# A change to a kernel

A Trainium2 kernel in raw Bass. Each change is traced through the code before it is run; then its result is given, and at the end why.

## The inputs

From the reference program:

~~~python
D_MODEL = 1024
BATCH = 1
SEQ = 256
DEPTH = 2
MLA_HEADS = 16
MLA_NOPE_DIM = 64
MLA_ROPE_DIM = 32
MLA_QK_DIM = MLA_NOPE_DIM + MLA_ROPE_DIM
MLA_V_DIM = 64
MLA_Q_RANK = 768
MLA_KV_RANK = 256
ROPE_THETA = 10000.0
Q_BLOCK = 128
LRU_WIDTH = 1024
LRU_BLOCKS = 4
LRU_BLOCK_W = LRU_WIDTH // LRU_BLOCKS
CONV_WIDTH = 4
LRU_C = 8.0
SWA_HEADS = 16
SWA_KV_HEADS = 2
SWA_GROUP = SWA_HEADS // SWA_KV_HEADS
SWA_HEAD_DIM = 64
WINDOW = 128
N_BRANCH = 3
D_FF = 4 * D_MODEL
EPS = 1e-6
IN_SIZES = (MLA_Q_RANK, MLA_KV_RANK, MLA_ROPE_DIM, LRU_WIDTH, LRU_WIDTH,
            SWA_HEADS * SWA_HEAD_DIM, SWA_KV_HEADS * SWA_HEAD_DIM, SWA_KV_HEADS * SWA_HEAD_DIM,
            N_BRANCH * D_MODEL)
D_IN = sum(IN_SIZES)
kernel_name = "hybrid_mla_rglru_swa_gated_block"
~~~

The reference program's inputs, by name, type and shape:

~~~text
x: float32 [1, 256, 1024]
norm1: float32 [2, 1024]
w_in: float32 [2, 1024, 7456]
mla_q_a_norm: float32 [2, 768]
mla_kv_a_norm: float32 [2, 256]
w_uq: float32 [2, 768, 1536]
w_ukv: float32 [2, 256, 2048]
mla_q_norm: float32 [2, 96]
mla_k_norm: float32 [2, 96]
conv_w: float32 [2, 4, 1024]
conv_b: float32 [2, 1024]
w_rg_a: float32 [2, 4, 256, 256]
b_rg_a: float32 [2, 1024]
w_rg_x: float32 [2, 4, 256, 256]
b_rg_x: float32 [2, 1024]
lru_lambda: float32 [2, 1024]
swa_q_norm: float32 [2, 64]
swa_k_norm: float32 [2, 64]
swa_sinks: float32 [2, 16]
w_branch: float32 [2, 3, 1024, 1024]
w_out: float32 [2, 1024, 1024]
norm2: float32 [2, 1024]
w_ff1: float32 [2, 1024, 4096]
w_ff2: float32 [2, 4096, 1024]
~~~

## The kernel

This version passes the check below. Parts that the changes do not touch are left out, as marked.

~~~python
from contextlib import ExitStack
import concourse.bass as bass
from concourse import mybir
F32 = mybir.dt.float32
F32R = mybir.dt.float32r
ACT = mybir.ActivationFunctionType
ALU = mybir.AluOpType
AX = mybir.AxisListType
P = 128
DEPTH = 2
D = 1024
SEQ = 256
DC = D // P
HEADS = 16
# ... lines 15 to 18 left out
RING = 3
UNIT = 16 * P
U_CQ, U_CKV, U_KK, U_LX, U_SQ, U_SV, U_RA, U_RX, U_LG = 0, 3, 4, 5, 9, 13, 14, 15, 16
U_UQ, U_UK, U_UV, U_GB, U_BB, U_GC, U_GA, U_BC, U_BA = 20, 28, 29, 30, 34, 38, 42, 46, 50
U_OUT, U_FF, UNITS = 54, 58, 90
UQ_COLS, SV_COLS = 12 * P, 8 * P
# ... lines 25 to 34 stand in the diff
               ("bra", 8), ("brx", 8), ("lam", 8), ("g2", 8), ("sink", 16))
PCOL, NPAR = {}, 0
# ... lines 37 to 43 stand in the diff
        self.sem, self.per, self.credit = sem, per_layer, credit
    def at(self, layer, n):
        return layer * self.per + (self.credit + n)
def trunk(nc, x_in, stream, params, cs_tab, mats, masks, out):
    with ExitStack() as ctx:
        def sb(name, shape, dt=F32):
            return ctx.enter_context(nc.sbuf_tensor(name, shape, dt))
        def sig(name, per, credit=0):
            return Signal(ctx.enter_context(nc.semaphore(name)), per, credit)
        raw = sb("raw", [P, RING, UNIT])
        whi = sb("whi", [P, RING, UNIT], F32R)
        wlo = sb("wlo", [P, RING, UNIT], F32R)
        xT = sb("xT", [P, DC, SEQ])
        H_hi, H_lo = sb("H_hi", [P, DC, SEQ], F32R), sb("H_lo", [P, DC, SEQ], F32R)
        Y_hi, Y_lo = sb("Y_hi", [P, DC, SEQ], F32R), sb("Y_lo", [P, DC, SEQ], F32R)
        Z_hi, Z_lo = sb("Z_hi", [P, DC, SEQ], F32R), sb("Z_lo", [P, DC, SEQ], F32R)
        QA = sb("QA", [P, HEADS, SEQ])
        XR = sb("XR", [P, DC, SEQ + 4])
        AB = sb("AB", [P, HEADS, SEQ])
        XC = sb("XC", [P, DC, SEQ])
        SQ = sb("SQ", [P, DC, SEQ])
        KK = sb("KK", [P, 2, SEQ])
        SV = sb("SV", [P, 2, P])
        sq_t = sb("sq_t", [P, 2, 512])
        sd = sb("sd", [P, 2, 512])
        shift = sb("shift", [P, SEQ])
        S = sb("S", [P, 2, 2, 384])
        PT = sb("PT", [P, 2, 2, 384])
        pl = sb("pl", [P, NPAR])
        par = sb("par", [P, DEPTH, NPAR])
        cs = sb("cs", [P, 3, SEQ])
        csg = sb("csg", [P, 2, SEQ])
        mat = sb("mat", [P, 8, P])
        mask = sb("mask", [P, 5 * P])
        zero = sb("zero", [P, P], F32R)
        eps = sb("eps", [P, 1])
        hb = sb("hb", [P, 2, DC])
        sp = sb("sp", [P, DEPTH, DC])
        mark = sb("mark", [P, 4])
        ls = sb("ls", [P, 2, DC])
# ... lines 84 to 90 stand in the diff
        def pc(name, i=0, n=1):
            return pl[:, PCOL[name] + i:PCOL[name] + i + n]
        acc = ctx.enter_context(nc.psum_tensor("acc", [P, 3, 512], F32))
        big = ctx.enter_context(nc.psum_tensor("big", [P, 4, 512], F32))
        po = ctx.enter_context(nc.psum_tensor("po", [P, 512], F32))
# ... lines 96 to 100 left out
        evacuated = [sig(f"evacuated{b}", FILLS // 2, 1) for b in range(2)]
        const_in = sig("const_in", 0)
        setup = sig("setup", 0)
# ... lines 104 to 109 stand in the diff
        xn_ready = sig("xn_ready", 8)
        lat_ready = sig("lat_ready", 4)
        h_hi, h_lo = sig("h_hi", 8), sig("h_lo", 8)
# ... lines 113 to 115 left out
        rope_in = sig("rope_in", 9)
        rope_shifted = sig("rope_shifted", 9)
        roped = sig("roped", 9, 1)
        lru_exp = sig("lru_exp", 2)
        lru_term = sig("lru_term", 1)
        lru_root = sig("lru_root", 1)
# ... lines 122 to 131 stand in the diff
        exped = sig("exped", 16)
        probs_ready = sig("probs_ready", 16, 2)
# ... lines 134 to 142 left out
        dve_chain = sig("dve_chain", DVE_CHAIN)
# ... lines 144 to 155 left out
        def filled(l, t):
            s, n = ends[t]
            return s.sem, s.at(l, n)
        def read_out(l, t):
            s = evacuated[t % 2]
            return s.sem, s.at(l, t // 2 + 1)
        block = ctx.enter_context(nc.Block())
        @block.sync
        def _(sp_):
            sp_.dma_start(xT[:, :, :], x_in).then_inc(const_in.sem, 16)
            sp_.dma_start(par[:, :, :], params).then_inc(const_in.sem, 16)
            for s in range(RING):
                sp_.dma_start(raw[:, s, :], stream[s, :, :]).then_inc(raw_in[s].sem, 16)
                if s == 0:
                    sp_.dma_start(mat[:, :, :], mats).then_inc(const_in.sem, 16)
# ... lines 171 to 181 left out
        def _(act):
            sc = nc.scalar
            def split_hi(l, u, cols=UNIT, it=0, slot=None):
# ... lines 185 to 187 left out
                sc.activation(whi[:, s, 0:cols], raw[:, s, 0:cols], ACT.Copy).then_inc(hi_ready.sem, 1)
            def bank(t):
                return acc[:, t % 2, :]
            def two(ap):
                return ap.rearrange("p c t -> p (c t)")
            def evac_copy(l, t, dst, func=ACT.Copy, **kw):
                act.wait_ge(*filled(l, t))
                sc.activation(dst, bank(t), func, **kw).then_inc(evacuated[t % 2].sem, 1)
            def evac_conv(l, g):
                t = T_LX + g
                act.wait_ge(*filled(l, t))
                sc.activation(XR[:, 2 * g:2 * g + 2, 3:259], bank(t), ACT.Copy)
                for h in range(2):
                    c = 2 * g + h
# ... lines 202 to 213 stand in the diff
                sc.activation(sd[:, e % 2, 0:n], acc[:, 2, 0:n], ACT.Sqrt, bias=eps[:, 0:1])\
                  .then_inc(root_done.sem, 1)
            def hi_pair(l, dst, g, src, ready, n, done, **kw):
                act.wait_ge(ready.sem, ready.at(l, n))
                sc.activation(dst[:, 2 * g:2 * g + 2, :], src, ACT.Copy, **kw).then_inc(done.sem, 1)
            def shift_rows(l, r, lo_src, hi_src):
                act.wait_ge(rope_in.sem, rope_in.at(l, r + 1))
# ... lines 221 to 242 stand in the diff
                act.wait_ge(probs_ready.sem, probs_ready.at(l, i - 1))
                for j in range(2):
                    sc.activation(S[:, b, j, 0:128], S[:, b, j, 0:128], ACT.Exp,
                                  bias=nm[:, b, 2 * j:2 * j + 1], accum_out=rs[:, b, 2 * j:2 * j + 1])
                    last = sc.activation(S[:, b, j, 128:384], S[:, b, j, 128:384], ACT.Exp,
                                         bias=nm[:, b, 2 * j + 1:2 * j + 2],
                                         accum_out=rs[:, b, 2 * j + 1:2 * j + 2])
                if kind:
                    act.wait_ge(sink_in.sem, sink_in.at(l, i + 1))
                    last = sc.activation(se[:, b, :], se[:, b, :], ACT.Exp)
                last.then_inc(exped.sem, 1)
            def turn_out(l, i):
# ... lines 255 to 258 left out
                sc.activation(PT[:, b, :, :], big[:, 2:4, 0:384], ACT.Copy).then_inc(pt_ready.sem, 1)
            def o_out(l, i):
                act.wait_ge(o_done.sem, o_done.at(l, i + 1))
                dst = (Y_hi if i < 8 else Z_hi)[:, i % 8, :]
                sc.activation(dst, po[:, 0:SEQ], ACT.Copy).then_inc(o_hi.sem, 1)
# ... lines 264 to 268 left out
            sc.activation(spt[:, 1, :], spt[:, 0, :], ACT.Exp, scale=-1.0).then_inc(abs_lam.sem, 1)
            act.wait_ge(setup.sem, 1)
            with act.Fori(0, DEPTH) as l:
                for g in range(4):
                    act.wait_ge(x_ready.sem, x_ready.at(l, g - 3))
                    sc.activation(QA[:, 8 + 2 * g:10 + 2 * g, :], xT[:, 2 * g:2 * g + 2, :], ACT.Square)\
                      .then_inc(x_squared.sem, 1)
                split_hi(l, 0)
                root(l, E_N1, SEQ)
                for g in range(4):
                    hi_pair(l, H_hi, g, XR[:, 2 * g:2 * g + 2, 3:259], xn_ready, g + 1, h_hi)
                    if g == 1:
                        split_hi(l, 1)
# ... lines 282 to 290 stand in the diff
                split_hi(l, 8)
                for g in range(4):
                    hi_pair(l, Y_hi, g, QA[:, 2 * g:2 * g + 2, :], lat_ready, g + 1, lat_hi)
                root(l, E_KK)
                evac_conv(l, 1)
                split_hi(l, 9)
                shift_rows(l, 0, KK[0:32, 1, :], KK[96:128, 1, :])
                evac_conv(l, 2)
                split_hi(l, 10)
                evac_conv(l, 3)
                split_hi(l, 11)
# ... lines 302 to 322 stand in the diff
                    for g in range(4):
                        t = T_RA + 4 * gate + g
                        act.wait_ge(*filled(l, t))
                        for h in range(2):
                            c = 2 * g + h
                            last = sc.activation(AB[:, 8 * gate + c, :], acc[:, t % 2, h * 256:h * 256 + 256],
                                                 ACT.Tanh, bias=hb[:, gate, c:c + 1], scale=0.5)
                        last.then_inc(evacuated[t % 2].sem, 1)
                split_hi(l, 18)
                lterm = QA[:, 8:16, :].rearrange("p c t -> p (c t)")
                for t in (T_RA + 2, T_RA + 3):
                    act.wait_ge(*read_out(l, t))
                for c in range(DC):
# ... lines 336 to 338 left out
                for g in range(4):
                    evac_copy(l, T_LG + g, XR[:, 2 * g:2 * g + 2, 3:259])
                    split_hi(l, 19 + g, UQ_COLS if 19 + g >= U_UQ else UNIT)
                    if g == 0:
                        act.wait_ge(lru_exp.sem, lru_exp.at(l, 1))
                        for c in range(DC):
                            last = sc.activation(AB[:, c, :], AB[:, c, :], ACT.Exp, bias=ls[:, 0, c:c + 1],
                                                 scale=ls[:, 0, c:c + 1])
                        last.then_inc(lru_exp.sem, 1)
                    if g == 1:
                        act.wait_ge(lru_term.sem, lru_term.at(l, 1))
                        sc.activation(lterm, lterm, ACT.Sqrt, scale=0.25).then_inc(lru_root.sem, 1)
                for t in (T_LG + 2, T_LG + 3):
                    act.wait_ge(*read_out(l, t))
# ... lines 353 to 368 stand in the diff
                    t = T_UK + g
                    act.wait_ge(*filled(l, t))
                    for h in range(2):
                        p0 = 64 * h
# ... lines 373 to 379 stand in the diff
                    t = T_UV + g
                    act.wait_ge(*filled(l, t))
                    sc.activation(V[:, g // 2, 512 * (g % 2):512 * (g % 2) + 512], bank(t), ACT.Copy)\
                      .then_inc(evacuated[t % 2].sem, 1)
                for s in range(18):
                    u = U_GB + s
                    if s >= 1:
                        t = T_GB + s - 1
                        if s <= 4:
                            evac_copy(l, t, XR[:, 2 * s - 2:2 * s, 3:259], ACT.Tanh, scale=0.5)
                        elif 9 <= s <= 16:
                            c = 2 * (s - 9)
# ... lines 392 to 404 stand in the diff
                    if s < 16:
                        softmax_exp(l, s, s < 8)
                o_out(l, 15)
                for u in range(U_GB + 18, U_OUT):
                    split_hi(l, u + 2)
                    if u - U_BA - 1 >= 0:
                        g = u - U_BA - 1
                        hi_pair(l, H_hi, g, XR[:, 2 * g:2 * g + 2, 3:259], sum_ready, g + 1, mg_hi, scale=0.5)
                hi_pair(l, H_hi, 3, XR[:, 6:8, 3:259], sum_ready, 4, mg_hi, scale=0.5)
                for u in range(U_OUT, U_OUT + 4):
                    split_hi(l, u + 2)
                    if u > U_OUT:
                        g = u - U_OUT - 1
                        act.wait_ge(*read_out(l, T_OUT + g))
                        sc.activation(QA[:, 8 + 2 * g:10 + 2 * g, :], xT[:, 2 * g:2 * g + 2, :], ACT.Square)\
                          .then_inc(x_squared.sem, 1)
                act.wait_ge(*read_out(l, T_OUT + 3))
                sc.activation(QA[:, 14:16, :], xT[:, 6:8, :], ACT.Square).then_inc(x_squared.sem, 1)
# ... lines 423 to 425 left out
                def relu_pair(j, it=0):
# ... lines 427 to 431 left out
                    sc.activation(H_hi[:, 2 * slot:2 * slot + 2, :], QA[:, 2 * slot:2 * slot + 2, :],
                                  ACT.Square).then_inc(f_hi.sem, 1)
# ... lines 434 to 447 left out
        def _(dve):
            v = nc.vector
            n_chain = [0]
            def link(ins):
                n_chain[0] += 1
                return ins.then_inc(dve_chain.sem, 1)
# ... lines 454 to 488 left out
            dve.sem_inc(evacuated[0].sem, 1)
            dve.sem_inc(evacuated[1].sem, 1)
            dve.sem_inc(x_ready.sem, 4)
            dve.sem_inc(normed.sem, 2)
# ... lines 493 to 495 left out
            with dve.Fori(0, DEPTH) as l:
# ... lines 497 to 499 left out
                def inverse(e, n=512):
                    dve.wait_ge(root_done.sem, root_done.at(l, e + 1))
                    link(v.reciprocal(sd[:, e % 2, 0:n], sd[:, e % 2, 0:n]))
                    linked()
                def norm_x(e, gain, n0):
                    hi, lo = (H_hi, H_lo) if n0 == 0 else (Y_hi, Y_lo)
                    inverse(e, SEQ)
                    for g in range(5):
                        if g < 4:
                            for c in (2 * g, 2 * g + 1):
                                last = v.scalar_tensor_tensor(XR[:, c, 3:259], xT[:, c, :], pc(gain, c),
# ... lines 511 to 514 left out
                    v.memset(mark[:, n0 // 4:n0 // 4 + 1], 0.0).then_inc(normed.sem, 1)
                def conv(g):
                    dve.wait_ge(*read_out(l, T_LX + g))
                    for k in (2, 1, 0):
                        if k < 2:
                            linked()
                        for c in (2 * g, 2 * g + 1):
                            last = v.scalar_tensor_tensor(XC[:, c, :], XR[:, c, k:k + SEQ],
# ... lines 523 to 526 left out
                def rope_add(r, rows):
                    dve.wait_ge(rope_shifted.sem, rope_shifted.at(l, r + 1))
                    for p0, dst in rows:
                        last = v.tensor_tensor(dst, dst, shift[p0:p0 + 32, :], ALU.add)
                    last.then_inc(roped.sem, 1)
                def q_rope(g):
                    rope_add(g + 1, ((64, QA[64:96, 2 * g, :]), (32, QA[32:64, 2 * g + 1, :])))
# ... lines 534 to 552 left out
                for c in range(8):
                    half = c // 6
                    last = v.scalar_tensor_tensor(QA[:, c, :], QA[:, c, :], pc("cqg", c),
# ... lines 556 to 559 left out
                v.memset(mark[:, 3:4], 0.0).then_inc(normed.sem, 1)
# ... lines 561 to 564 left out
                v.scalar_tensor_tensor(KK[:, 0, :], KK[:, 0, :], pc("skg"), sd[:, E_KK % 2, 0:SEQ],
                                       ALU.mult, ALU.mult)
                link(v.scalar_tensor_tensor(KK[:, 1, :], KK[:, 1, :], pc("krg"), sd[:, E_KK % 2, SEQ:512],
                                            ALU.mult, ALU.mult))
# ... lines 569 to 571 left out
                v.tensor_tensor(KK[:, 1, :], KK[:, 1, :], cs[:, 2, :], ALU.mult).then_inc(rope_in.sem, 1)
                v.memset(mark[:, 2:3], 0.0).then_inc(normed.sem, 1)
                conv(0)
                rope_add(0, ((64, KK[64:96, 1, :]), (32, KK[32:64, 1, :])))
                for g in range(1, 4):
                    split_lo(l, 9 + g)
                    conv(g)
# ... lines 579 to 586 stand in the diff
                dve.wait_ge(*read_out(l, T_RX + 2))
                link(v.scalar_tensor_tensor(AB[:, 8:16, :], AB[:, 8:16, :], 1.0, XC[:, :, :],
                                            ALU.add, ALU.mult))
                split_lo(l, 19)
                dve.wait_ge(lru_exp.sem, lru_exp.at(l, 2))
                link(v.tensor_tensor(QA[:, 0:8, :], AB[:, 0:8, :], AB[:, 0:8, :], ALU.mult))
                linked()
                v.scalar_tensor_tensor(QA[:, 8:16, :], QA[:, 0:8, :], 1.0, QA[:, 8:16, :],
                                       ALU.add, ALU.mult).then_inc(lru_term.sem, 1)
                split_lo(l, 20, UQ_COLS)
                dve.wait_ge(lru_root.sem, lru_root.at(l, 1))
                link(v.tensor_tensor(AB[:, 8:16, :], AB[:, 8:16, :], QA[:, 8:16, :], ALU.mult))
                split_lo(l, 21, UQ_COLS)
                linked()
                for c in range(DC):
                    last = link(v.tensor_tensor_scan(XC[:, c, :], AB[:, c, :], AB[:, 8 + c, :], 0.0,
                                                     ALU.mult, ALU.add))
                split_lo(l, 22, UQ_COLS)
                dve.wait_ge(lru_gelu.sem, lru_gelu.at(l, 1))
                linked()
# ... lines 607 to 639 stand in the diff
                    if i >= 2:
# ... lines 641 to 648 stand in the diff
                                             mask[:, 256:640].unsqueeze(1).to_broadcast([P, 2, 384]),
                                             ALU.add))
                    linked()
                    nm2 = nm[:, b, :].rearrange("p (h t) -> p h t", h=2)
                    last = v.tensor_reduce(nm2[:, :, 0], S[:, b, :, 0:128], axis=AX.X, op=ALU.max, negate=True)
                    if kind:
                        link(last)
                    last = v.tensor_reduce(nm2[:, :, 1], S[:, b, :, 128:384], axis=AX.X, op=ALU.max,
                                           negate=True)
                    if not kind:
# ... lines 659 to 664 left out
                    v.scalar_tensor_tensor(nm2, sk, -1.0, nm2, ALU.mult, ALU.min).then_inc(masked.sem, 1)
# ... lines 666 to 668 left out
                def normalise(i, kind):
# ... lines 670 to 677 left out
                    v.tensor_tensor(S[:, b, :, 0:128], S[:, b, :, 0:128],
                                    rs2[:, :, 0:1].to_broadcast([P, 2, 128]), ALU.mult)
                    v.tensor_tensor(S[:, b, :, 128:384], S[:, b, :, 128:384],
                                    rs2[:, :, 1:2].to_broadcast([P, 2, 256]), ALU.mult)\
                     .then_inc(probs_ready.sem, 1)
                def o_rest(i):
                    dve.wait_ge(o_hi.sem, o_hi.at(l, i + 1))
                    hi, lo = (Y_hi, Y_lo) if i < 8 else (Z_hi, Z_lo)
                    v.tensor_tensor(lo[:, i % 8, :], po[:, 0:SEQ], hi[:, i % 8, :].bitcast(F32),
                                    ALU.subtract).then_inc(o_lo.sem, 1)
                def gate_mul(dst, th, t):
                    dve.wait_ge(*filled(l, t))
                    return v.scalar_tensor_tensor(dst, th, 1.0, acc[:, t % 2, :].rearrange(
# ... lines 691 to 696 stand in the diff
                        t = T_GB + s - 1
                        c = 2 * (s - 5)
                        dve.wait_ge(*read_out(l, T_GB + s - 5))
                        gate_mul(XR[:, c:c + 2, 3:259], XR[:, c:c + 2, 3:259], t)\
                            .then_inc(evacuated[t % 2].sem, 1)
                    if s == 17:
                        t = T_BC
                        dve.wait_ge(*read_out(l, T_GC))
                        dve.wait_ge(*filled(l, t))
                        tm = QA[:, 0:2, :]
                        gate_mul(tm, AB[:, 0:2, :], t).then_inc(evacuated[t % 2].sem, 1)
                        dve.wait_ge(*read_out(l, t))
                        link(v.tensor_tensor(XR[:, 0:2, 3:259], XR[:, 0:2, 3:259], tm, ALU.add))
                    split_lo(l, u + 2)
                    if s >= 3:
# ... lines 712 to 722 stand in the diff
                    tm = QA[:, c:c + 2, :]
                    dve.wait_ge(*read_out(l, T_GC + k))
                    gate_mul(tm, AB[:, (0 if k < 4 else 8) + c:(0 if k < 4 else 8) + c + 2, :], t)\
                        .then_inc(evacuated[t % 2].sem, 1)
                    dve.wait_ge(*read_out(l, t))
                    last = v.tensor_tensor(XR[:, c:c + 2, 3:259], XR[:, c:c + 2, 3:259], tm, ALU.add)
                    if k < 4:
                        link(last)
# ... lines 731 to 740 left out
                for g in range(4):
# ... lines 742 to 744 left out
                    dve.wait_ge(*filled(l, t))
                    v.tensor_tensor(xT[:, 2 * g:2 * g + 2, :], xT[:, 2 * g:2 * g + 2, :],
                                    acc[:, t % 2, :].rearrange("p (c t) -> p c t", c=2), ALU.add)\
                     .then_inc(evacuated[t % 2].sem, 1)
# ... lines 749 to 751 left out
                def relu_rest(j, it=0):
# ... lines 753 to 755 left out
                    v.tensor_tensor(fq, fr, fr, ALU.mult).then_inc(f_square.sem, 1)
# ... lines 757 to 781 left out
        def _(pool):
            for l in range(DEPTH):
                pool.wait_ge(ob_ready.sem, ob_ready.at(l, 4))
                pool.wait_ge(roped.sem, roped.at(l, 1))
                nc.gpsimd.memset(AB[96:128, 0:16:2, :], 0.0).then_inc(k_rows.sem, 1)
                nc.gpsimd.memset(AB[0:32, 1:16:2, :], 0.0).then_inc(k_rows.sem, 1)
# ... lines 788 to 792 left out
        def _(pe):
            mm = nc.tensor.matmul
# ... lines 795 to 799 left out
            def pair(l, u, t, op, kc, arrive=None):
                pe.wait_ge(lo_ready.sem, lo_ready.at(l, u + 1))
                pe.wait_ge(*read_out(l, t - 2))
                for h in range(2):
                    for k in range(kc):
                        if arrive and h == 0 and k % 2 == 0:
                            pe.wait_ge(arrive[0].sem, arrive[0].at(l, arrive[1] + k // 2 + 1))
                        last = product(acc[:, t % 2, 256 * h:256 * h + 256], u % RING, (h * kc + k) * P,
                                       op[0][:, k, :], op[1][:, k, :], k == 0, k == kc - 1)
                last.then_inc(unit_used.sem, 1)
            def mean(l, e, half, m, n, last):
                for k, src in enumerate(m):
                    ins = mm(acc[:, 2, 256 * half:256 * half + 256], mat[:, n, :], src,
                             start=(k == 0), stop=(k == len(m) - 1))
                if last:
                    ins.then_inc(mean_done.sem, 1)
            def mean_pair(l, e, t, m0, m1):
                pe.wait_ge(*read_out(l, t))
                pe.wait_ge(root_done.sem, root_done.at(l, e))
# ... lines 819 to 839 stand in the diff
                        ins = mm(acc[:, 2, 0:256], mat[:, M1024, :], QA[:, 8 + k, :], start=(k == 0),
                                 stop=(k == 7))
                ins.then_inc(mean_done.sem, 1)
            def scores(l, i):
# ... lines 844 to 851 stand in the diff
                for j in range(2):
                    if i < 8:
                        q, k = SQ[64 * j:64 * j + 64, i, :], KK[64 * j:64 * j + 64, 0, :]
                    else:
                        q, k = QA[:, 2 * (i - 8) + j, :], AB[:, 2 * (i - 8) + j, :]
                    mm(big[:, j, 0:128], q[:, 0:128], k[:, 0:128], start=True, stop=True)
                    last = mm(big[:, j, 128:384], q[:, 128:256], k[:, 0:256], start=True, stop=True)
# ... lines 859 to 868 left out
            def values(l, i):
# ... lines 870 to 872 left out
                for j in range(2):
                    for k in range(2):
# ... lines 875 to 879 left out
                        dst = po[64 * j:64 * j + 64, 128 * k:256]
# ... lines 881 to 886 left out
            with pe.Fori(0, DEPTH) as l:
                mean_x(l, E_N1, 0)
                for u in range(5):
                    pair(l, u, u, h_op, 8, (h_lo, 0) if u == 0 else None)
                for t in (2, 3):
                    pe.wait_ge(*read_out(l, t))
                pe.wait_ge(root_done.sem, root_done.at(l, E_CQ))
                mean(l, E_CQ, 0, [QA[:, 8 + k, :] for k in range(6)], M768, False)
                mean(l, E_CQ, 1, [QA[:, 14 + k, :] for k in range(2)], M256, True)
                pair(l, 5, 5, h_op, 8)
                mean_pair(l, E_KK, T_KK, M64, M32)
                for u in range(6, 9):
                    pair(l, u, u, h_op, 8)
# ... lines 900 to 918 stand in the diff
                    for n in range(4):
                        t = T_RA + 4 * gate + n
                        pe.wait_ge(*read_out(l, t - 2))
                        if gate == 0:
                            pe.wait_ge(xc_lo.sem, xc_lo.at(l, n + 1))
                        for m in range(2):
                            for k in range(2):
                                last = product(acc[:, t % 2, 256 * m:256 * m + 256], u % RING,
                                               (n * 4 + m * 2 + k) * P, Z_hi[:, 2 * n + k, :],
                                               Z_lo[:, 2 * n + k, :], k == 0, k == 1)
                        last.then_inc((unit_used if n == 3 else part_done).sem, 1)
                for g in range(4):
# ... lines 931 to 938 stand in the diff
                    t = T_UK + g
                    pe.wait_ge(*read_out(l, t - 2))
                    for h in range(2):
                        for k in range(2):
                            last = product(acc[:, t % 2, 256 * h:256 * h + 256], U_UK % RING,
# ... lines 944 to 961 stand in the diff
                    u, t = U_GB + s, T_GB + s
                    if 4 <= s < 8:
                        pair(l, u, t, z_op, 8, (ob_lo, 0) if s == 4 else None)
                    elif s < 16:
                        pair(l, u, t, h_op, 8)
                    else:
# ... lines 968 to 976 stand in the diff
                        values(l, s - 2)
                for u in range(U_BC + 2, U_OUT):
# ... lines 979 to 983 left out
                mean_x(l, E_N2, 4)
# ... lines 985 to 1038 left out
        m, at = np.zeros((P, P), np.float32), 0
# ... lines 1040 to 1048 left out
    before = np.where(k > q, 0, NEG).astype(np.float32)
# ... lines 1050 to 1111 left out
        put("kng", np.tile(kn[:64], 2))
# ... lines 1113 to 1123 left out
~~~

## The check

Each version is built for the chip and then run in the instruction-level simulator with its race detector on. The run must end, and the outputs must be finite and agree with the reference within bounds. A version can fail by a data race, a semaphore race, a deadlock, NaN or inf, wrong values, a read of memory that it has not written, or a refusal by the build. The simulator fills memory that was never written with NaN and refuses most reads of bytes that still belong to an earlier tile.

## Change 1, to the kernel above

~~~diff
--- before.py
+++ after.py
@@ -25,10 +25,12 @@
 T_CQ, T_CKV, T_KK, T_LX, T_SQ, T_SV, T_RA, T_RX, T_LG = 0, 3, 4, 5, 9, 13, 14, 18, 22
 T_UQ, T_UK, T_UV, T_GB, T_BB, T_GC, T_GA, T_BC, T_BA = 26, 34, 38, 42, 46, 50, 54, 58, 62
 T_OUT, FILLS = 66, 70
-E_N1, E_CQ, E_KK, E_UQ, E_LATE, E_N2, MEANS = 0, 1, 2, 3, 7, 15, 16
-EARLY_Q = E_LATE - E_UQ
-LATE = ((0, "k", 0), (2, "k", 1), (4, "k", 2), (6, "q", 4), (8, "k", 3), (9, "q", 5), (10, "q", 6),
-        (12, "q", 7))
+E_N1, E_CQ, E_KK, E_N2, MEANS = 0, 1, 2, 3, 4
+M_SQ, M_UQ, M_UK, SUMS = 0, 4, 12, 16
+C_SQ, C_UQ, C_UK, TOK = 0, 32, 160, 192
+SPREAD = (("q", 0), ("q", 1), ("q", 2), ("q", 3), ("k", 0), ("q", 4), ("k", 1), ("q", 5), ("k", 2),
+          ("q", 6), ("k", 3), ("q", 7))
+SPREAD_AT = -3
 FF_J = 16
 PARAM_SIZES = (("g1", 8), ("cqg", 6), ("ckvg", 2), ("qge", 1), ("qgo", 1), ("kng", 1), ("krg", 1),
                ("sqg", 1), ("skg", 1), ("cw0", 8), ("cw1", 8), ("cw2", 8), ("cw3", 8), ("cb", 8),
@@ -37,7 +39,7 @@
 for _name, _n in PARAM_SIZES:
     PCOL[_name] = NPAR
     NPAR += _n
-DVE_CHAIN = 132
+DVE_CHAIN = 120
 ACT_CHAIN = 4
 class Signal:
     def __init__(self, sem, per_layer, credit=0):
@@ -84,7 +86,7 @@
         spt = sb("spt", [P, 5, DEPTH * DC])
         nm = sb("nm", [P, 2, 4])
         se = sb("se", [P, 2, 4])
-        rq = sb("rq", [P, 4 * DC])
+        tok = sb("tok", [P, TOK])
         rs = sb("rs", [P, 2, 4])
         V = XC[:, :, :].rearrange("p c t -> p (c t)").rearrange("p (k n) -> p k n", k=2)
         IDENT, M1024, M768, M256, MEVEN, MODD, M64, M32 = range(8)
@@ -104,6 +106,12 @@
         abs_lam = sig("abs_lam", 0)
         x_ready = sig("x_ready", 4, 4)
         x_squared = sig("x_squared", 8)
+        summed = sig("summed", SUMS)
+        tok_root = sig("tok_root", 4)
+        tok_inv = sig("tok_inv", 3)
+        fanned = sig("fanned", len(SPREAD))
+        spread = sig("spread", len(SPREAD))
+        scaled = sig("scaled", len(SPREAD))
         mean_done = sig("mean_done", MEANS)
         root_done = sig("root_done", MEANS)
         normed = sig("normed", MEANS, 2)
@@ -122,10 +130,7 @@
         lru_gelu = sig("lru_gelu", 1)
         ob_ready = sig("ob_ready", 4)
         ob_hi, ob_lo = sig("ob_hi", 4), sig("ob_lo", 4)
-        swa_summed = sig("swa_summed", 4)
-        swa_root = sig("swa_root", 1)
         k_rows = sig("k_rows", 4)
-        late_squared = sig("late_squared", len(LATE))
         scores_done = sig("scores_done", 16)
         masked = sig("masked", 16)
         sink_in = sig("sink_in", 8)
@@ -202,12 +207,18 @@
                     last = sc.activation(XC[:, c, :], acc[:, t % 2, 256 * h:256 * h + 256], ACT.Identity,
                                          bias=pc("cb", c), scale=pc("cw3", c))
                 last.then_inc(evacuated[t % 2].sem, 1)
-            def evac_squares(l, t, dst, sq_dst, e=None):
-                act.wait_ge(*filled(l, t))
-                sc.activation(dst, bank(t), ACT.Copy)
-                if e is not None:
-                    act.wait_ge(mean_done.sem, mean_done.at(l, e - 1))
-                sc.activation(sq_dst, bank(t), ACT.Square).then_inc(evacuated[t % 2].sem, 1)
+            def squares(l, m, t):
+                if m == 1:
+                    act.wait_ge(mean_done.sem, mean_done.at(l, E_KK + 1))
+                elif m:
+                    act.wait_ge(summed.sem, summed.at(l, m - 1))
+                sc.activation(sq_t[:, (m + 1) % 2, :], bank(t), ACT.Square)\
+                  .then_inc(evacuated[t % 2].sem, 1)
+            def token_root(l, m, c0, c1):
+                b = m // 4
+                act.wait_ge(summed.sem, summed.at(l, m + 1))
+                sc.activation(tok[:, c0:c1], big[:, b, 0:c1 - c0], ACT.Sqrt, bias=eps[:, 0:1])\
+                  .then_inc(tok_root.sem, 1)
             def root(l, e, n=512):
                 act.wait_ge(mean_done.sem, mean_done.at(l, e + 1))
                 act.wait_ge(normed.sem, normed.at(l, e - 1))
@@ -221,22 +232,23 @@
                 act.wait_ge(roped.sem, roped.at(l, r))
                 sc.activation(shift[32:64, :], lo_src, ACT.Copy)
                 sc.activation(shift[64:96, :], hi_src, ACT.Copy).then_inc(rope_shifted.sem, 1)
-            def q_shift(l, g):
-                shift_rows(l, g + 1, QA[0:32, 2 * g + 1, :], QA[96:128, 2 * g, :])
-            def late_squares(l, n):
-                _, kind, g = LATE[n]
-                b = (E_LATE + n) % 2
-                act.wait_ge(*read_out(l, (T_UQ if kind == "q" else T_UK) + g))
-                act.wait_ge(mean_done.sem, mean_done.at(l, E_LATE + n - 1))
-                if kind == "q":
-                    sc.activation(sq_t[:, b, :], two(QA[:, 2 * g:2 * g + 2, :]), ACT.Square)\
-                      .then_inc(late_squared.sem, 1)
-                else:
-                    sc.activation(sq_t[0:64, b, :].rearrange("p (c t) -> p c t", c=2),
-                                  AB[0:64, 4 * g:4 * g + 3:2, :], ACT.Square)
-                    sc.activation(sq_t[64:128, b, :].rearrange("p (c t) -> p c t", c=2),
-                                  AB[64:128, 4 * g + 1:4 * g + 4:2, :], ACT.Square)\
-                      .then_inc(late_squared.sem, 1)
+            def fan_and_shift(l, pos):
+                n = pos - SPREAD_AT
+                if 0 <= n < len(SPREAD):
+                    kind, g = SPREAD[n]
+                    c0, w = (C_UQ + 16 * g, 4) if kind == "q" else (C_UK + 8 * g, 2)
+                    act.wait_ge(tok_inv.sem, tok_inv.at(l, 3 if kind == "k" else 1 + g // 4))
+                    if n >= 2:
+                        act.wait_ge(spread.sem, spread.at(l, n - 1))
+                    else:
+                        act.wait_ge(normed.sem, normed.at(l, E_KK + 1))
+                    sc.activation(sd[:, n % 2, :].rearrange("p (g f) -> p g f", g=4 * w),
+                                  tok[:, c0:c0 + 4 * w].unsqueeze(2).to_broadcast([P, 4 * w, P // w]),
+                                  ACT.Copy).then_inc(fanned.sem, 1)
+                n = pos - 2 - SPREAD_AT
+                if 0 <= n < len(SPREAD) and SPREAD[n][0] == "q":
+                    g = SPREAD[n][1]
+                    shift_rows(l, g + 1, QA[0:32, 2 * g + 1, :], QA[96:128, 2 * g, :])
             def softmax_exp(l, i, kind):
                 b = i % 2
                 act.wait_ge(masked.sem, masked.at(l, i + 1))
@@ -282,9 +294,14 @@
                 split_hi(l, 2)
                 for u in range(1, 5):
                     c = 2 * (u - 1)
-                    evac_squares(l, u - 1, two(QA[:, c:c + 2, :]), two(QA[:, 8 + c:10 + c, :]))
+                    act.wait_ge(*filled(l, u - 1))
+                    sc.activation(two(QA[:, c:c + 2, :]), bank(u - 1), ACT.Copy)
+                    sc.activation(two(QA[:, 8 + c:10 + c, :]), bank(u - 1), ACT.Square)\
+                      .then_inc(evacuated[(u - 1) % 2].sem, 1)
                     split_hi(l, u + 2)
-                evac_squares(l, T_KK, two(KK[:, :, :]), sq_t[:, E_KK % 2, :], E_KK)
+                act.wait_ge(*filled(l, T_KK))
+                sc.activation(two(KK[:, :, :]), bank(T_KK), ACT.Copy)
+                sc.activation(sq_t[:, 0, :], bank(T_KK), ACT.Square).then_inc(evacuated[T_KK % 2].sem, 1)
                 split_hi(l, 7)
                 root(l, E_CQ)
                 evac_conv(l, 0)
@@ -302,21 +319,14 @@
                 for g in range(4):
                     act.wait_ge(*filled(l, T_SQ + g))
                     sc.activation(two(SQ[:, 2 * g:2 * g + 2, :]), bank(T_SQ + g), ACT.Copy)
-                    if g < 2:
-                        act.wait_ge(mean_done.sem, mean_done.at(l, E_KK + 1))
-                    else:
-                        act.wait_ge(swa_summed.sem, swa_summed.at(l, g - 1))
-                    sc.activation(sq_t[:, (g + 1) % 2, :], bank(T_SQ + g), ACT.Square)\
-                      .then_inc(evacuated[(T_SQ + g) % 2].sem, 1)
+                    squares(l, M_SQ + g, T_SQ + g)
                     split_hi(l, 12 + g, SV_COLS if 12 + g == U_SV else UNIT)
                     hi_pair(l, Z_hi, g, XC[:, 2 * g:2 * g + 2, :], conv_ready, g + 1, xc_hi)
                 act.wait_ge(*filled(l, T_SV))
                 sc.activation(SV[:, :, :].rearrange("p k n -> p (k n)"), acc[:, T_SV % 2, 0:256], ACT.Copy)\
                   .then_inc(evacuated[T_SV % 2].sem, 1)
                 split_hi(l, 16)
-                act.wait_ge(swa_summed.sem, swa_summed.at(l, 4))
-                sc.activation(rq[:, :], po[:, 256:256 + 4 * DC], ACT.Sqrt, bias=eps[:, 0:1])\
-                  .then_inc(swa_root.sem, 1)
+                token_root(l, M_SQ + 3, C_SQ, C_UQ)
                 for gate in range(2):
                     if gate:
                         split_hi(l, 17)
@@ -353,16 +363,13 @@
                 sc.activation(XR[:, :, 3:259], XR[:, :, 3:259], ACT.Gelu_apprx_tanh).then_inc(lru_gelu.sem, 1)
                 for g in range(8):
                     u = U_UQ + 1 + g
-                    if g < EARLY_Q:
-                        evac_squares(l, T_UQ + g, two(QA[:, 2 * g:2 * g + 2, :]),
-                                     sq_t[:, (E_UQ + g) % 2, :], E_UQ + g)
-                    else:
-                        evac_copy(l, T_UQ + g, two(QA[:, 2 * g:2 * g + 2, :]))
+                    act.wait_ge(*filled(l, T_UQ + g))
+                    sc.activation(two(QA[:, 2 * g:2 * g + 2, :]), bank(T_UQ + g), ACT.Copy)
+                    squares(l, M_UQ + g, T_UQ + g)
                     split_hi(l, u + 2, UQ_COLS if u + 2 < U_UK else UNIT)
-                    if 1 <= g <= EARLY_Q:
-                        root(l, E_UQ + g - 1)
-                    if 2 <= g <= EARLY_Q + 1:
-                        q_shift(l, g - 2)
+                    if g == 5:
+                        token_root(l, M_UQ + 3, C_UQ, C_UQ + 64)
+                    fan_and_shift(l, g - 9)
                     if g in (3, 4, 5, 6):
                         hi_pair(l, Z_hi, g - 3, XC[:, 2 * (g - 3):2 * (g - 3) + 2, :], ob_ready, g - 2, ob_hi)
                 for g in range(4):
@@ -373,7 +380,10 @@
                         last = sc.activation(AB[p0:p0 + 64, 4 * g + h:4 * g + h + 3:2, :],
                                              acc[p0:p0 + 64, t % 2, :].rearrange("p (c t) -> p c t", c=2),
                                              ACT.Copy)
-                    last.then_inc(evacuated[t % 2].sem, 1)
+                    squares(l, M_UK + g, t)
+                    if g == 0:
+                        token_root(l, M_UQ + 7, C_UQ + 64, C_UK)
+                        fan_and_shift(l, -1)
                 split_hi(l, 31)
                 act.wait_ge(ob_lo.sem, ob_lo.at(l, 4))
                 for g in range(4):
@@ -392,13 +402,9 @@
                             evac_copy(l, t, two(AB[:, c:c + 2, :]), ACT.Tanh, scale=0.5)
                     if 2 <= s:
                         turn_out(l, s - 2)
-                    for n, (start, kind, g) in enumerate(LATE):
-                        if s == start + 2 and kind == "q":
-                            q_shift(l, g)
-                        if s == start + 1:
-                            root(l, E_LATE + n)
-                        if s == start:
-                            late_squares(l, n)
+                    if s == 0:
+                        token_root(l, M_UK + 3, C_UK, TOK)
+                    fan_and_shift(l, s)
                     split_hi(l, u + 2)
                     if 3 <= s:
                         o_out(l, s - 3)
@@ -579,8 +585,8 @@
                 for g in range(4):
                     split_lo(l, 13 + g, SV_COLS if 13 + g == U_SV else UNIT)
                     lo_pair(l, Z_lo, Z_hi, g, XC[:, 2 * g:2 * g + 2, :], xc_hi, g + 1, xc_lo)
-                dve.wait_ge(swa_root.sem, swa_root.at(l, 1))
-                link(v.reciprocal(rq[:, :], rq[:, :]))
+                dve.wait_ge(tok_root.sem, tok_root.at(l, 1))
+                link(v.reciprocal(tok[:, C_SQ:C_UQ], tok[:, C_SQ:C_UQ]))
                 split_lo(l, 17)
                 split_lo(l, 18)
                 dve.wait_ge(*read_out(l, T_RX + 3))
@@ -607,33 +613,43 @@
                 for g in range(4):
                     v.tensor_tensor(XC[:, 2 * g:2 * g + 2, :], XC[:, 2 * g:2 * g + 2, :],
                                     XR[:, 2 * g:2 * g + 2, 3:259], ALU.mult).then_inc(ob_ready.sem, 1)
-                def q_pair(g, e):
-                    inverse(e)
-                    qf = QA[:, 2 * g:2 * g + 2, :].rearrange("p c t -> p (c t)")
-                    v.tensor_tensor(qf, qf, sd[:, e % 2, :], ALU.mult).then_inc(normed.sem, 1)
-                    dve.wait_ge(normed.sem, normed.at(l, e + 1))
-                    v.tensor_tensor(QA[:, 2 * g:2 * g + 2, :], QA[:, 2 * g:2 * g + 2, :], csg[:, :, :],
-                                    ALU.mult).then_inc(rope_in.sem, 1)
+                def token_inverse(r, c0, c1):
+                    dve.wait_ge(tok_root.sem, tok_root.at(l, r + 1))
+                    v.reciprocal(tok[:, c0:c1], tok[:, c0:c1]).then_inc(tok_inv.sem, 1)
+                def scale_heads(pos):
+                    n = pos - 1 - SPREAD_AT
+                    if 0 <= n < len(SPREAD):
+                        kind, g = SPREAD[n]
+                        dve.wait_ge(spread.sem, spread.at(l, n + 1))
+                        if kind == "q":
+                            qf = QA[:, 2 * g:2 * g + 2, :].rearrange("p c t -> p (c t)")
+                            v.tensor_tensor(qf, qf, acc[:, 2, :], ALU.mult).then_inc(scaled.sem, 1)
+                            dve.wait_ge(scaled.sem, scaled.at(l, n + 1))
+                            v.tensor_tensor(QA[:, 2 * g:2 * g + 2, :], QA[:, 2 * g:2 * g + 2, :],
+                                            csg[:, :, :], ALU.mult).then_inc(rope_in.sem, 1)
+                        else:
+                            for h in range(2):
+                                p0 = 64 * h
+                                kd = AB[p0:p0 + 64, 4 * g + h:4 * g + h + 3:2, :]
+                                last = v.scalar_tensor_tensor(
+                                    kd, kd, pc("kng")[p0:p0 + 64, :],
+                                    acc[p0:p0 + 64, 2, :].rearrange("p (c t) -> p c t", c=2),
+                                    ALU.mult, ALU.mult)
+                            last.then_inc(scaled.sem, 1)
+                    if 0 <= n - 1 < len(SPREAD) and SPREAD[n - 1][0] == "q":
+                        q_rope(SPREAD[n - 1][1])
                 for g in range(8):
                     u = U_UQ + 1 + g
                     split_lo(l, u + 2, UQ_COLS if u + 2 < U_UK else UNIT)
-                    if 1 <= g <= EARLY_Q:
-                        q_pair(g - 1, E_UQ + g - 1)
-                    if 2 <= g <= EARLY_Q + 1:
-                        q_rope(g - 2)
                     if g in (4, 5, 6, 7):
                         lo_pair(l, Z_lo, Z_hi, g - 4, XC[:, 2 * (g - 4):2 * (g - 4) + 2, :], ob_hi, g - 3,
                                 ob_lo)
+                    if g == 5:
+                        token_inverse(1, C_UQ, C_UQ + 64)
+                    scale_heads(g - 9)
                 split_lo(l, 31)
-                def k_four(g, e):
-                    inverse(e)
-                    for h in range(2):
-                        p0 = 64 * h
-                        kd = AB[p0:p0 + 64, 4 * g + h:4 * g + h + 3:2, :]
-                        last = v.scalar_tensor_tensor(
-                            kd, kd, pc("kng")[p0:p0 + 64, :],
-                            sd[p0:p0 + 64, e % 2, :].rearrange("p (c t) -> p c t", c=2), ALU.mult, ALU.mult)
-                    last.then_inc(normed.sem, 1)
+                token_inverse(2, C_UQ + 64, C_UK)
+                scale_heads(-1)
                 def mask_max(i, kind):
                     b = i % 2
                     dve.wait_ge(scores_done.sem, scores_done.at(l, i + 1))
@@ -641,8 +657,8 @@
                         dve.wait_ge(turned.sem, turned.at(l, i - 1))
                     if kind:
                         for j, t in ((0, 0), (0, 1), (1, 0), (1, 1)):
-                            cols, q = slice(128 * t, 128 + 256 * t), 4 * i + 2 * t + j
-                            link(v.scalar_tensor_tensor(S[:, b, j, cols], big[:, j, cols], rq[:, q:q + 1],
+                            cols, q = slice(128 * t, 128 + 256 * t), C_SQ + 4 * i + 2 * t + j
+                            link(v.scalar_tensor_tensor(S[:, b, j, cols], big[:, j, cols], tok[:, q:q + 1],
                                                         mask[:, cols], ALU.mult, ALU.add))
                     else:
                         link(v.tensor_tensor(S[:, b, :, :], big[:, 0:2, 0:384],
@@ -691,6 +707,8 @@
                         "p (c t) -> p c t", c=2), ALU.add, ALU.mult)
                 for s in range(18):
                     u = U_GB + s
+                    if s == 0:
+                        token_inverse(3, C_UK, TOK)
                     if s < 16:
                         mask_max(s, int(s < 8))
                     if 5 <= s <= 8:
@@ -712,11 +730,7 @@
                         o_rest(s - 3)
                     if s < 16:
                         normalise(s, int(s < 8))
-                    for n, (start, kind, g) in enumerate(LATE):
-                        if s == start + 2 and kind == "q":
-                            q_rope(g)
-                        if s == start + 1:
-                            (q_pair if kind == "q" else k_four)(g, E_LATE + n)
+                    scale_heads(s)
                 o_rest(15)
                 for k in range(1, 8):
                     t, c = T_BC + k, 2 * (k % 4)
@@ -819,21 +833,31 @@
                 b = e % 2
                 mean(l, e, 0, [sq_t[:, b, 0:256]], m0, False)
                 mean(l, e, 1, [sq_t[:, b, 256:512]], m1, True)
-            def swa_sums(l, g):
-                pe.wait_ge(*read_out(l, T_SQ + g))
+            def sums(l, m, t, m0, m1, step):
+                c0 = (m % 4) * 4 * (P // step)
+                pe.wait_ge(*read_out(l, t))
+                w = P // step
                 for c in range(2):
-                    for t in range(2):
-                        at = 256 + 4 * (2 * g + c) + 2 * t
-                        last = mm(po[:, at:at + 2], sq_t[:, (g + 1) % 2, 256 * c + 128 * t:256 * c + 128 * t + 128],
-                                  mat[:, M64, 0:P:64], start=True, stop=True)
-                last.then_inc(swa_summed.sem, 1)
-            def late_mean(l, n, kind):
-                e, b = E_LATE + n, (E_LATE + n) % 2
-                pe.wait_ge(late_squared.sem, late_squared.at(l, n + 1))
-                pe.wait_ge(root_done.sem, root_done.at(l, e))
-                mean(l, e, 0, [sq_t[:, b, 0:256]], MEVEN if kind == "q" else M64, False)
-                mean(l, e, 1, [sq_t[:, b, 256:512]], MODD if kind == "q" else M64, True)
+                    for half in range(2):
+                        at = c0 + (2 * c + half) * w
+                        cols = slice(256 * c + 128 * half, 256 * c + 128 * half + 128)
+                        last = mm(big[:, m // 4, at:at + w], sq_t[:, (m + 1) % 2, cols],
+                                  mat[:, m1 if c else m0, 0:P:step], start=True, stop=True)
+                last.then_inc(summed.sem, 1)
+            def spread_root(l, pos):
+                n = pos - SPREAD_AT
+                if not 0 <= n < len(SPREAD):
+                    return
+                pe.wait_ge(fanned.sem, fanned.at(l, n + 1))
+                if n:
+                    pe.wait_ge(scaled.sem, scaled.at(l, n))
+                for c in range(4):
+                    cols = slice(128 * c, 128 * c + 128)
+                    last = mm(acc[:, 2, cols], sd[:, n % 2, cols], mat[:, IDENT, :], start=True, stop=True)
+                last.then_inc(spread.sem, 1)
             def mean_x(l, e, n0):
+                if e == E_N2:
+                    pe.wait_ge(scaled.sem, scaled.at(l, len(SPREAD)))
                 for g in range(4):
                     pe.wait_ge(x_squared.sem, x_squared.at(l, n0 + g + 1))
                     for k in (2 * g, 2 * g + 1):
@@ -844,8 +868,7 @@
                 if i >= 8:
                     if i == 8:
                         pe.wait_ge(k_rows.sem, k_rows.at(l, 4))
-                    e_k = E_LATE + [n for n, x in enumerate(LATE) if x[1:] == ("k", (i - 8) // 2)][0]
-                    pe.wait_ge(normed.sem, normed.at(l, e_k + 1))
+                    pe.wait_ge(scaled.sem, scaled.at(l, SPREAD.index(("k", (i - 8) // 2)) + 1))
                     pe.wait_ge(roped.sem, roped.at(l, i - 8 + 2))
                 if i:
                     pe.wait_ge(masked.sem, masked.at(l, i))
@@ -900,19 +923,19 @@
                 for g in range(4):
                     pair(l, U_SQ + g, T_SQ + g, h_op, 8)
                     if g:
-                        swa_sums(l, g - 1)
+                        sums(l, M_SQ + g - 1, T_SQ + g - 1, M64, M64, 64)
                 pe.wait_ge(lo_ready.sem, lo_ready.at(l, U_SV + 1))
                 pe.wait_ge(*read_out(l, T_SV - 2))
                 for k in range(2):
                     for c in range(8):
-                        tok = slice(128 * k, 128 * k + 128)
+                        tokens = slice(128 * k, 128 * k + 128)
                         s, w = U_SV % RING, slice(c * P, c * P + P)
                         dst = acc[:, T_SV % 2, 128 * k:128 * k + 128]
-                        mm(dst, H_hi[:, c, tok], whi[:, s, w], start=(c == 0), stop=False)
-                        mm(dst, H_hi[:, c, tok], wlo[:, s, w], start=False, stop=False)
-                        last = mm(dst, H_lo[:, c, tok], whi[:, s, w], start=False, stop=(c == 7))
+                        mm(dst, H_hi[:, c, tokens], whi[:, s, w], start=(c == 0), stop=False)
+                        mm(dst, H_hi[:, c, tokens], wlo[:, s, w], start=False, stop=False)
+                        last = mm(dst, H_lo[:, c, tokens], whi[:, s, w], start=False, stop=(c == 7))
                 last.then_inc(unit_used.sem, 1)
-                swa_sums(l, 3)
+                sums(l, M_SQ + 3, T_SQ + 3, M64, M64, 64)
                 for gate in range(2):
                     u = U_RA + gate
                     pe.wait_ge(lo_ready.sem, lo_ready.at(l, u + 1))
@@ -931,8 +954,9 @@
                     pair(l, U_LG + g, T_LG + g, h_op, 8)
                 for g in range(8):
                     pair(l, U_UQ + g, T_UQ + g, y_op, 6, (lat_lo, 0) if g == 0 else None)
-                    if 1 <= g <= EARLY_Q:
-                        mean_pair(l, E_UQ + g - 1, T_UQ + g - 1, MEVEN, MODD)
+                    if g:
+                        sums(l, M_UQ + g - 1, T_UQ + g - 1, MEVEN, MODD, 32)
+                    spread_root(l, g - 10)
                 pe.wait_ge(lo_ready.sem, lo_ready.at(l, U_UK + 1))
                 pe.wait_ge(lat_lo.sem, lat_lo.at(l, 4))
                 for g in range(4):
@@ -944,18 +968,25 @@
                                            ((2 * g + h) * 2 + k) * P, Y_hi[:, 6 + k, :], Y_lo[:, 6 + k, :],
                                            k == 0, k == 1)
                     last.then_inc((unit_used if g == 3 else part_done).sem, 1)
+                    if g == 0:
+                        sums(l, M_UQ + 7, T_UQ + 7, MEVEN, MODD, 32)
+                    else:
+                        sums(l, M_UK + g - 1, T_UK + g - 1, M64, M64, 64)
+                spread_root(l, -2)
                 pe.wait_ge(lo_ready.sem, lo_ready.at(l, U_UV + 1))
                 for g in range(4):
                     t = T_UV + g
                     pe.wait_ge(*read_out(l, t - 2))
-                    tok = slice(128 * (g // 2), 128 * (g // 2) + 128)
+                    tokens = slice(128 * (g // 2), 128 * (g // 2) + 128)
                     for k in range(2):
                         w = slice(1024 * k + 512 * (g % 2), 1024 * k + 512 * (g % 2) + 512)
                         s, dst = U_UV % RING, acc[:, t % 2, :]
-                        mm(dst, Y_hi[:, 6 + k, tok], whi[:, s, w], start=(k == 0), stop=False)
-                        mm(dst, Y_hi[:, 6 + k, tok], wlo[:, s, w], start=False, stop=False)
-                        last = mm(dst, Y_lo[:, 6 + k, tok], whi[:, s, w], start=False, stop=(k == 1))
+                        mm(dst, Y_hi[:, 6 + k, tokens], whi[:, s, w], start=(k == 0), stop=False)
+                        mm(dst, Y_hi[:, 6 + k, tokens], wlo[:, s, w], start=False, stop=False)
+                        last = mm(dst, Y_lo[:, 6 + k, tokens], whi[:, s, w], start=False, stop=(k == 1))
                     last.then_inc((unit_used if g == 3 else part_done).sem, 1)
+                sums(l, M_UK + 3, T_UK + 3, M64, M64, 64)
+                spread_root(l, -1)
                 for s in range(18):
                     if s < 16:
                         scores(l, s)
@@ -968,9 +999,7 @@
                         if s == 16:
                             pe.wait_ge(o_lo.sem, o_lo.at(l, 8))
                         pair(l, u, t, y_op, 8)
-                    for n, (start, kind, g) in enumerate(LATE):
-                        if s == start:
-                            late_mean(l, n, kind)
+                    spread_root(l, s)
                     if 1 <= s <= 16:
                         turn(l, s - 1)
                     if 2 <= s:
~~~

### Trace

1. Hunks, in order.
- Constants: MEANS 16→4, E_N2 15→3; SUMS=16, TOK=192; SPREAD has 12 entries, SPREAD_AT=-3.
- DVE_CHAIN 132→120. `rq` (32 floats) becomes `tok` (192 floats).
- Semaphores: `summed`, `tok_root`, `tok_inv`, `fanned`, `spread`, `scaled` added; `swa_summed`, `swa_root`, `late_squared` removed.
- ACT: `squares` (sq_t), `token_root` (big→tok), `fan_and_shift` (tok→sd) replace the root and late_squares calls.
- DVE: `token_inverse` and `scale_heads` replace `q_pair` and `k_four`; mask_max reads `tok`.
- PE: `sums` (sq_t→big bank m//4), `spread_root` (sd→acc bank 2); a new wait in `mean_x`; `tok` slices renamed `tokens`.

2. Does the space hold? In bytes per partition: raw/whi/wlo 73728; xT 8192; H, Y, Z 49152. Running total 131072. QA 16384, XR 8320, AB 16384, XC 8192, SQ 8192, KK 2048, SV 1024, sq_t 4096, sd 4096, shift 1024, S 6144, PT 6144 give 213120. NPAR=110, so pl 440 and par 880; cs 3072, csg 2048, mat 4096, mask 2560, zero 512, eps to ls 212, spt 320, nm/se/rs 96 give 227356. The old rq makes 227484; tok makes 228124. The passing total exceeds 208 KiB, so that limit does not bind here; the Trainium skill's SBUF page gives 224 KiB (229376) active. Remaining of that, before any reserve: 1252 bytes, enough for small alignment losses but the exact builder limit is not printed.

3. Counts. `inverse` holds one link; 4 early plus 8 late calls vanish, 132-12=120. normed per layer: norm_x twice (marks 0, 1), mark 3, mark 2, so 4. mean_done and root_done: N1, CQ, KK, N2, so 4. summed: 4+8+4=16. tok_root: m=3, 7, 11, 15. tok_inv: three, because the SQ reciprocal uses `link`. fanned, spread and scaled get 12 each. All match.

4. Is sq_t overwritten before PE reads it? Slot is (m+1)%2. KK squares use slot 0, which `mean_pair` reads with e=2. m=0 takes slot 1; m=1 takes slot 0 after `mean_done.at(l, E_KK + 1)`. For m≥2, `summed.at(l, m - 1)` means sums 0..m-2 are done, the slot's prior reader. At a layer's start, ACT has already waited for summed 16 in `token_root(l, M_UK + 3...)`, covering the unguarded KK and m=0 writes.

5. Sum columns. SQ: w=2, 8 columns per m, 32 in big bank 0. UQ: w=4, 16 per m, 64 each in banks 1 and 2. UK: 32 in bank 3. tok ranges 0:32, 32:96, 96:160, 160:192 agree with `big[:, b, 0:c1-c0]`. Each matmul has start and stop. The Trainium skill's PSUM page says first_mm clears bits over the bank, not data, so earlier columns survive.

6. Can PE and ACT meet in one big bank? While ACT reads bank 0 after m=3, the next sums (m=4) go to bank 1; m=8 goes to bank 2, m=12 to bank 3. scores(0) writes banks 0 and 1 after PE has waited for T_UK evacuations, which ACT issues after the m=3 and m=7 roots. ACT's queue is strict FIFO per that same page. Bank 3's root is at ACT s=0, ahead of softmax_exp(0). turn(0) writes banks 2 and 3 at PE s=1; its own waits are left out, but `spread_root(l, 0)` earlier on PE waits `fanned.at(l, 4)`, attached to a fan after that root, so the order is printed anyway.

7. Positions. ACT n=pos+3: UQ g=6 gives 0, g=7 gives 1, UK g=0 gives 2, s=0 gives 3, s=8 gives 11. PE: UQ g=7 gives 0, after UK 1, after UV 2, s=0 gives 3, s=8 gives 11. DVE n=pos+2: g=7 gives 0, the -1 call 1, s=0 gives 2, s=9 gives 11; rope is one position later, ending at s=10. Every n occurs once per engine.

8. Deadlock at the beginning? ACT g=5 waits summed 8, supplied by PE after pair g=4. DVE g=5 then inverts (tok_root 2), so ACT g=6 fans n=0 on tok_inv 1. PE g=7 spreads n=0; DVE g=7 scales it. Pair g=7 needs unit 27's low part, which DVE split at g=4, before its stall. ACT UK g=0: summed 12 comes from PE's UK g=0; fan n=2 needs spread 1; shift of q0 needs rope_in 2, from DVE g=7. PE's n=1 needs fanned 2 and scaled 1. DVE's n=1 follows `split_lo(l, 31)` and tok_root 3, both reachable. PE's n=2 needs scaled 2. No cycle.

9. Middle and last trips. At s, PE's n=s+3 needs scaled s+3, from the end of DVE s (n=s+2). DVE needs scores(s), issued ahead of the spread, and exp(s). ACT s before exp needs pair s-1, turn(s-2) and values(s-3), all on PE by s-1; fan n=s+3 needs spread s+2, from PE s-2. DVE n=s+2 needs spread s+3, from PE s-1. At s=0, `token_inverse(3...)` needs summed 16, before PE's loop; ACT's k fan at s=1 waits tok_inv 3. At s=8 the same holds with n=11, and DVE finishes at s=9. The stall on PE is slow but finite.

10. sd and acc bank 2. Fan n≥2 waits `spread.at(l, n - 1)`, so PE has read that slot. n=0 and 1 wait `normed.at(l, E_KK + 1)`, after DVE's reads of CQ and KK roots. PE rewrites acc bank 2 after `scaled.at(l, n)`; scaled sits on the only instruction(s) that read that bank, and the csg multiply reads SBUF alone. mean N2 waits scaled 12. root(E_N2) writes sd slot 1 after mean_done, itself behind spread 11.

11. Values. sd column idx*(P/w)+f holds token p's inverse root for that feature block; with 128-column chunks as the stationary operand and IDENT moving, the output is [feature, token] in acc columns 256c+128·half. That matches QA pairs and the K view. Even heads use MEVEN, odd MODD. Sampling columns 0, 32, 64, 96 assumes constant 32-column blocks; the matrices' lines are left out, but the row slices 64:96, 96:128 and 0:32, 32:64 fit that grouping.

12. Heads and consumers. scores(8) waits scaled 5 (k0, DVE s=2); scores(14) waits scaled 11 (s=8); scores(15) waits roped for q7, at s=10. Tanh overwrites AB[0:2] at s=9 after filled T_GB+8, whose pair follows scores(8). DVE's in-place RAW on QA waits its own `scaled`; the rope add is behind rope_shifted, which followed rope_in.

13. Operand rules. Each DVE multiply has at most one PSUM input; K's second half uses partitions 64:128 on both inputs. The broadcast with step 0 is an ACT source, and sd is written densely. No GpSimd access to PSUM is added.

14. Forecast: a pass. The riskiest new access is the rewrite of acc bank 2 by `spread_root`, closed by `pe.wait_ge(scaled.sem, scaled.at(l, n))`. Remaining doubt lies in the 1252-byte margin and the unseen mean matrices.

Verdict before the run: it passes the check (chance of passing: 88 in 100).

### Result

The version passed the check.

## Why change 1 passed

A near version failed with a data race:

~~~text
PsumBankConflict: PSUM bank conflict (core 0): Activation READ(po) and the earlier PE WRITE(po) both use PSUM bank 7, partitions 0-31, and nothing orders them: the earlier instruction is PE instruction #1230 and engine Activation is only synchronized with PE instructions through #1226.
Prior Instruction I-3980 :  PE Matmult out=[dt.float32@po_set+364:[[512, 128], [1, 4]]] in=[dt.float32@mat_set+640:[[1024, 128], [32, 4]], dt.float32@sq_t_set+896:[[1024, 128], [1, 128]]] start_tensor_calc=True stop_tensor_calc=True tile_size=(128, 128) tile_position=(0, 0)  update:S[summed]++1
[cut]
~~~

From that version to this one (the hunks that bear on the fault; 5 others are left out):

~~~diff
--- before.py
+++ after.py
@@ -216,6 +216,7 @@
                   .then_inc(evacuated[t % 2].sem, 1)
             def token_root(l, m, c0, c1):
+                b = m // 4
                 act.wait_ge(summed.sem, summed.at(l, m + 1))
-                sc.activation(tok[:, c0:c1], po[:, 256 + c0:256 + c1], ACT.Sqrt, bias=eps[:, 0:1])\
+                sc.activation(tok[:, c0:c1], big[:, b, 0:c1 - c0], ACT.Sqrt, bias=eps[:, 0:1])\
                   .then_inc(tok_root.sem, 1)
             def root(l, e, n=512):
@@ -833,12 +834,13 @@
                 mean(l, e, 0, [sq_t[:, b, 0:256]], m0, False)
                 mean(l, e, 1, [sq_t[:, b, 256:512]], m1, True)
-            def sums(l, m, t, c0, m0, m1, step):
+            def sums(l, m, t, m0, m1, step):
+                c0 = (m % 4) * 4 * (P // step)
                 pe.wait_ge(*read_out(l, t))
                 w = P // step
                 for c in range(2):
                     for half in range(2):
-                        at = 256 + c0 + (2 * c + half) * w
+                        at = c0 + (2 * c + half) * w
                         cols = slice(256 * c + 128 * half, 256 * c + 128 * half + 128)
-                        last = mm(po[:, at:at + w], sq_t[:, (m + 1) % 2, cols],
+                        last = mm(big[:, m // 4, at:at + w], sq_t[:, (m + 1) % 2, cols],
                                   mat[:, m1 if c else m0, 0:P:step], start=True, stop=True)
                 last.then_inc(summed.sem, 1)
~~~

The easiest place to break is the overlap of ACT's square root with PE's next token sums. ACT at g=5 runs `token_root(l, M_UQ + 3, C_UQ, C_UQ + 64)`, which waits `summed.at(l, m + 1)`, that is eight sums in the layer. PE needs only `read_out` of T_UQ+4, given by ACT at g=4, to start the sum m=8, so nothing orders that sum against the read.

The near version put both in `po`. Its message names the PE write at po_set+364 = 256 + 32 + 64 + 12: m=8, c=1, half=1. The operand sq_t_set+896 is slot 1, columns 384 on, which agrees. ACT is synchronized through #1226 and the write is #1230, the last of the four matmuls of m=8. The reading instruction is cut from the message; it is likely this token_root.

This version writes `big[:, m // 4, at:at + w]` and reads `big[:, b, 0:c1 - c0]` with `b = m // 4`, so ACT reads bank 1 while m=8 writes bank 2. Each group's successor likewise lands in another bank. The deciding rule comes from the message and from the Trainium skill's PSUM page: two engines must be ordered per bank and 32-partition quadrant, and disjoint columns do not help.

On a chip. No chip run of this version is shown, and a pass in the simulator leaves that open.

The trace in hindsight. The forecast was right. Step 6 decided it: it asked whether PE and ACT meet in one `big` bank and found that m=4, m=8 and m=12 each open a new bank, with scores and turn ordered behind the reads. The near version's address agrees with the column layout of step 5, and its slot with step 4. The pass settles for the check the two doubts of step 14: the space, and the sampled mean matrices, whose lines are left out and on which step 11 rested.

To carry over. To carry over: when small PSUM results are gathered over several matmul groups and another engine reads one finished group, check that the next group, which may already be running, writes a different bank or 32-partition quadrant or waits for that read, because unordered accesses by two engines to separate columns of one bank and quadrant still conflict.
